# A change to a kernel

A Trainium2 kernel in Tile. Each change is traced through the code before it is run; then its result is given, and at the end why.

## The inputs

From the reference program:

~~~python
D_MODEL = 2048
BATCH = 1
SEQ = 256
DEPTH = 1
MIX_WIDTH = D_MODEL
ATTN_WIDTH = MIX_WIDTH // 2
LRU_WIDTH = MIX_WIDTH - ATTN_WIDTH
HEAD_DIM = 64
N_Q_HEADS = ATTN_WIDTH // HEAD_DIM
N_KV_HEADS = 4
Q_PER_KV = N_Q_HEADS // N_KV_HEADS
WINDOW = 128
BLOCK = 128
ROPE_THETA = 10000.0
LRU_BLOCK = 64
N_LRU_BLOCKS = LRU_WIDTH // LRU_BLOCK
CONV_WIDTH = 4
CONV_PAD_LEFT = 2
CONV_PAD_RIGHT = CONV_WIDTH - 1 - CONV_PAD_LEFT
LRU_C = 8.0
PEER_HEADS = 8
PEER_QDIM = 256
PEER_HALF = PEER_QDIM // 2
N_KEYS = 128
N_EXPERTS = N_KEYS * N_KEYS
PEER_TOPK = 16
PEER_CHUNK = 128
EPS = 1e-6
NEG = -1e30
Q_COLS = N_Q_HEADS * HEAD_DIM
KV_COLS = N_KV_HEADS * HEAD_DIM
IN_COLS = Q_COLS + 2 * KV_COLS + 2 * LRU_WIDTH
MLA_HEADS = 8
Q_LORA = 512
KV_LORA = 512
QK_NOPE = 128
QK_ROPE = 64
V_DIM = 128
Q_BLOCK = 128
DIL_HEADS = 8
DIL_DIM = 128
DIL_PATTERNS = ((128, 1), (512, 4), (2048, 16))
DIL_BLOCK = 64
N_BRANCH = 2
D_FF = -(-8 * D_MODEL // (3 * 256)) * 256
RMS_EPS = 1e-6
def setup_inputs(seed=0):
    out = dict(first_inputs(seed))
    for name, value in second_inputs(seed + 1).items():
        if name != "x":
            out[name + "_2"] = value
    return out
def setup_inputs(seed=0):
    import zlib
    import numpy as np
    out = dict(_drawn_inputs(seed))
    spreads = {}
    factors = {'sink': 8.0,
     'fwd_ba': 8.0,
     'fwd_bx': 8.0,
     'bwd_ba': 8.0,
     'bwd_bx': 8.0,
     'g_attn_out': 4.418,
     'g_lru_out': 5.018,
     'g_ffn': 8.0,
     'g_mix_2': 2.932,
     'b_gate_2': 8.0,
     'g_cq_2': 8.0,
     'g_ckv_2': 6.142,
     'g_q_nope_2': 8.0,
     'g_q_rope_2': 8.0,
     'g_k_nope_2': 8.0,
     'g_k_rope_2': 8.0,
     'g_q_dil_2': 8.0,
     'g_k_dil_2': 8.0,
     'g_ffn_2': 5.591}
    for name, (base, spread) in spreads.items():
        noise = np.random.default_rng([zlib.crc32(name.encode()), seed]).standard_normal(out[name].shape)
        drawn = base * np.exp(spread * noise) if base else spread * noise
        out[name] = __import__('jax').numpy.asarray(drawn.astype(out[name].dtype))
    for name, factor in factors.items():
        out[name] = (out[name] * factor).astype(out[name].dtype)
    return out
~~~

## The kernel

This version passes the check below. Parts that the changes do not touch are left out, as marked.

~~~python
from contextlib import ExitStack, contextmanager
import numpy as np
import concourse.bacc as bacc
import concourse.bass as bass
import concourse.tile as tile
from concourse import mybir
from concourse._compat import with_exitstack
from concourse.bass_utils import run_bass_kernel_spmd
# ... lines 9 to 14 stand in the diff
ALU = mybir.AluOpType
AX = mybir.AxisListType
P = 128
T = 256
D = 2048
EPS = 1e-6
WB = 4
NEG = -1e30
# ... lines 23 to 29 left out
for _n, _w in _VECS:
    VO[_n] = _o
    _o += _w
NV = _o
_ROWS = [("sink", 16), ("g_qr", 64), ("g_kr", 64), ("g_final", 2048), ("b_gate", 4096)]
RO = {}
_o = 0
for _n, _w in _ROWS:
# ... lines 38 to 43 stand in the diff
    V, S, G, TE = nc.vector, nc.scalar, nc.gpsimd, nc.tensor
    def pool(name, bufs=1, space=None, stack=ctx):
        kw = {"space": space} if space is not None else {}
        return stack.enter_context(tc.tile_pool(name=name, bufs=bufs, **kw))
    const = pool("const")
    wp = pool("wp")
    xp = pool("xp")
    pp = pool("pp", 8, bass.MemoryType.PSUM)
    dp = pool("dp", 1, bass.MemoryType.DRAM)
    sm = pool("sm", 2)
    def bank(name="bk"):
        tg, nb = {"lin": ("lin", 3), "tp": ("tp", 2), "sc": ("sc", 2), "z": ("sc", 2)}.get(name, ("x", 1))
        return pp.tile([P, 512], F32, tag=tg, name=name, bufs=nb)
    def small(shape, name, dt=F32, bufs=2):
        return sm.tile(shape, dt, tag=name, name=name, bufs=bufs)
# ... lines 59 to 61 left out
    ones = const.tile([P, 1], F32, tag="ones", name="ones")
    G.memset(ones, 1.0)
    vec = const.tile([P, NV], F32, tag="vec", name="vec")
    S.dma_start(vec, A["vecs"])
    rope = const.tile([P, 2, 2, 64], F32, tag="rope", name="rope")
    S.dma_start(rope, A["rope"])
    rows = const.tile([P, 144], F32, tag="rows", name="rows")
    S.dma_start(rows, A["rows"][0:144].partition_broadcast(P))
    sinkp = const.tile([P, 16], F32, tag="sinkp", name="sinkp")
    V.tensor_copy(sinkp.rearrange("p (g e j) -> p g e j", e=2, j=2),
                  rows[:, 0:16].rearrange("p (g j e) -> p g e j", e=2, j=2))
# ... lines 73 to 84 stand in the diff
            for c in range(0, 1024, step):
                r, q = raw[:, e * 1024 + c:e * 1024 + c + step], slice(c, c + step)
                S.activation(h[:, q], r, AF.Copy)
                V.tensor_sub(l[:, q], r, h[:, q].bitcast(F32))
# ... lines 89 to 94 stand in the diff
        TE.matmul(ps, lhsT=xl, rhs=wh, start=False, stop=stop)
    def linear(w, n, xt, kts, kbase=0, before=None):
        ps = [bank("lin"), bank("lin")]
        for kt in kts:
            if before is not None:
                before(kt)
            wh, wl = wtile(w[n, kt], 512 if before is not None and kt == kts[0] else 2048)
            for e, tt in ((0, 0), (0, 1), (1, 0), (1, 1)):
                for k in (2 * e, 2 * e + 1):
                    xh, xl = xt(4 * (kt - kbase) + k)
                    t = slice(tt * P, (tt + 1) * P)
                    mm3(ps[tt], xh[:, t], xl[:, t], wh[k], wl[k],
                        kt == kts[0] and k == 0, kt == kts[-1] and k == 3)
        return ps
    def split(ps, hi, lo, g):
        if g is None:
            S.activation(hi, ps, AF.Copy)
            V.tensor_tensor(lo, ps, hi.bitcast(F32), op=ALU.subtract)
        else:
            S.activation(hi, ps, AF.Copy, scale=g)
            V.scalar_tensor_tensor(lo, ps, g, hi.bitcast(F32), op0=ALU.mult, op1=ALU.subtract)
    def tsplit(src, st, j0, n, gcol):
        for j in range(j0, j0 + n, 2):
            ps = bank("tp")
            for jj in range(2):
                for tt in range(2):
                    TE.transpose(ps[:, jj * T + tt * P:jj * T + (tt + 1) * P], src(tt, j + jj), ident)
# ... lines 122 to 124 left out
    def rsqrt(dst, src, n, scale):
        v = small([P, n], f"rs_v{n}")
        i = small([P, n], f"rs_i{n}", I32)
        t = small([P, n], f"rs_t{n}")
        V.tensor_scalar(v, src, scale, EPS, op0=ALU.mult, op1=ALU.add)
        V.tensor_scalar(i, v.bitcast(I32), 1, None, op0=ALU.logical_shift_right)
        V.tensor_scalar(dst.bitcast(I32), i, -1, 0x5F3759DF, op0=ALU.mult, op1=ALU.add)
        for _ in range(3):
            V.tensor_tensor(t, dst, dst, op=ALU.mult)
            V.scalar_tensor_tensor(t, t, -0.5, v, op0=ALU.mult, op1=ALU.mult)
            V.scalar_tensor_tensor(dst, t, 1.5, dst, op0=ALU.add, op1=ALU.mult)
    def junk():
        return small([P, 512], "junk", mybir.dt.bfloat16, bufs=1)
    def sqt():
        return small([P, 512], "sqt", bufs=2)
    def chunk_sq(dst, n):
        for tt in range(2):
            S.activation(junk(), xs[:, tt, n * 512:(n + 1) * 512], AF.Square,
                         accum_out=dst[:, tt, n:n + 1])
    class St:
        def __init__(self, pl, n, name):
# ... lines 146 to 148 left out
            while k < n:
                m = min(8, n - k)
                if m == 8:
                    self.t.append((pl.tile([P, 8, T], F32R, tag="st", name=name + "h"),
                                   pl.tile([P, 8, T], F32R, tag="st", name=name + "l"), 0))
                else:
                    b = pl.tile([P, 8, T], F32R, tag="st", name=name)
                    self.t.append((b, b, 4))
# ... lines 157 to 163 left out
    def rope_apply(dst1, dst2, x, sc, tt, H):
# ... lines 165 to 178 left out
    b1, s1 = ExitStack(), ExitStack()
# ... lines 180 to 183 left out
    maskb = ap_.tile([P, 2, T], F32, tag="mask", name="mask", bufs=1)
# ... lines 185 to 189 left out
        for tt in range(2):
# ... lines 191 to 201 left out
    S.activation(ey, ab, AF.Exp, scale=-1.0)
    den = lp.tile([P, 16], F32, tag="sp_d", name="sp_d")
    V.tensor_scalar(den, ey, 2.0, None, op0=ALU.add)
    V.reciprocal(den, den)
    V.tensor_tensor(ey, ey, den, op=ALU.mult)
    V.tensor_tensor(den, ey, ey, op=ALU.mult)
# ... lines 208 to 210 left out
        V.tensor_tensor(ser, ser, den, op=ALU.mult)
        V.tensor_scalar(ser, ser, 1.0 / (2 * k + 1), None, op0=ALU.add)
    V.tensor_tensor(ser, ser, ey, op=ALU.mult)
    V.tensor_scalar(ab, lam, -1.0, 0.0, op0=ALU.mult, op1=ALU.max)
    spc = lp.tile([P, 16], F32, tag="spc", name="spc")
    V.scalar_tensor_tensor(spc, ser, 2.0, ab, op0=ALU.mult, op1=ALU.add)
# ... lines 217 to 221 left out
    def lru_half(c, ps):
        xr = [None, None]
        for tt in range(2):
# ... lines 225 to 245 left out
        for d in range(2):
            rt = lp.tile([P, 4, T], F32, tag="rt", name="rt")
# ... lines 248 to 276 left out
            af, uf = a.rearrange("p a t -> p (a t)"), it.rearrange("p a t -> p (a t)")
# ... lines 278 to 287 left out
        lru_half(c, linear(WIN, c, xt, range(4), before=load_x if c == 0 else None))
    yl = St(stp, 8, "yl")
    ssl = small([P, 2, 2], "ssl")
    for c in range(2):
        ps = linear(WIN, 2 + c, xt, range(4))
        xg = []
        for tt in range(2):
# ... lines 295 to 315 left out
        V.tensor_reduce(ssl[:, :, c], sst[:, 0:16].rearrange("p (a b) -> p a b", a=2)[:, :, 0:4],
                        axis=AX.X, op=ALU.add)
    ssl1 = small([P, 2], "ssl1")
    V.tensor_reduce(ssl1, ssl, axis=AX.X, op=ALU.add)
    rl = small([P, 2], "rl")
    rsqrt(rl, ssl1, 2, 1.0 / 1024)
    ps = linear(WIN, 4, xt, range(4))
# ... lines 323 to 325 left out
    for tt in range(2):
# ... lines 327 to 357 left out
    def attn1(c, f, tt, qT):
# ... lines 359 to 361 left out
        for e in range(2):
            ps = bank("sc")
            b = slice(e * 64, e * 64 + 64)
            for j in range(2):
                TE.matmul(ps[:, j * T:(j + 1) * T], lhsT=qT[b, 2 * f + j, tt * P:(tt + 1) * P],
                          rhs=kT[b, g, :], start=True, stop=True)
            V.tensor_tensor(s[:, 2 * e:2 * e + 2, :], ps.rearrange("p (a t) -> p a t", a=2),
                            maskb[:, tt, :].unsqueeze(1).to_broadcast([P, 2, T]), op=ALU.add)
        nm = small([P, 4], "nm1")
        V.tensor_reduce(nm, s, axis=AX.X, op=ALU.max)
        sk = sinkp[:, h0:h0 + 4]
        V.tensor_tensor(nm, nm, sk, op=ALU.max)
        V.tensor_scalar(nm, nm, -1.0, None, op0=ALU.mult)
        l = small([P, 4], "l1")
        for h in range(4):
            S.activation(s[:, h, :], s[:, h, :], AF.Exp, bias=nm[:, h:h + 1], accum_out=l[:, h:h + 1])
        e = small([P, 4], "e1")
        V.tensor_tensor(e, sk, nm, op=ALU.add)
        S.activation(e, e, AF.Exp)
        V.tensor_tensor(l, l, e, op=ALU.add)
        ob = bank("ob")
# ... lines 383 to 386 left out
        for j in range(2):
            xh, xl = ya(h0 // 2 + j)
            t = slice(tt * P, (tt + 1) * P)
            split(ob[:, j * P:(j + 1) * P], xh[:, t], xl[:, t], vcol("g_attn", h0 // 2 + j))
        for j in range(2):
            TE.matmul(ob[:, T:T + 1], lhsT=sq[:, j * P:(j + 1) * P], rhs=ones, start=j == 0, stop=j == 1)
        V.tensor_copy(ssa[:, tt, g:g + 1], ob[:, T:T + 1])
    for c in range(2):
        ps = linear(WIN, 5 + c, xt, range(4))
        qsb = []
        for tt in range(2):
# ... lines 398 to 400 left out
            qsb.append(q)
        qT = ap_.tile([P, 4, T], F32, tag="qT", name="qT", bufs=2)
        for j in range(0, 4, 2):
            tp = bank("tp")
            for jj in range(2):
                for tt in range(2):
                    TE.transpose(tp[:, jj * T + tt * P:jj * T + (tt + 1) * P],
                                 qsb[tt][:, 2 * (j + jj):2 * (j + jj) + 2, :].rearrange("p a d -> p (a d)"),
                                 ident)
            S.activation(qT[:, j:j + 2, :], tp.rearrange("p (a t) -> p a t", a=2), AF.Copy, scale=0.125)
# ... lines 411 to 413 left out
    ssa1 = small([P, 2], "ssa1")
    V.tensor_reduce(ssa1, ssa, axis=AX.X, op=ALU.add)
    ra = small([P, 2], "ra")
    rsqrt(ra, ssa1, 2, 1.0 / 1024)
    def resid(n, ps, r):
        for tt in range(2):
            x = xs[:, tt, n * 512:(n + 1) * 512]
            if r is None:
                V.tensor_tensor(x, ps[tt], x, op=ALU.add)
            else:
                V.scalar_tensor_tensor(x, ps[tt], r[:, tt:tt + 1], x, op0=ALU.mult, op1=ALU.add)
    for n in range(4):
        resid(n, linear(A["w_out"], n, yl, range(2, 4), 2), rl)
    ss1 = small([P, 2, 4], "ssx")
    x1t = St(stp, 16, "x1t")
    for n in range(4):
        resid(n, linear(A["w_out"], n, ya, range(0, 2)), ra)
        tsplit(lambda tt, j: xs[:, tt, j * P:(j + 1) * P], x1t, 4 * n, 4, lambda j: vcol("g_ffn", j))
        chunk_sq(ss1, n)
    ss1s = small([P, 2], "ss2")
    V.tensor_reduce(ss1s, ss1, axis=AX.X, op=ALU.add)
# ... lines 435 to 450 stand in the diff
    for n in range(4):
        ps = linear(A["w_pq"], n, x1t, range(4))
        qs = []
        for tt in range(2):
            q = rq.tile([P, 512], F32, tag="rq", name="rq", bufs=2)
            S.activation(q, ps[tt], AF.Copy, scale=r1[:, tt:tt + 1])
            qs.append(q)
        qT = rq.tile([P, 4, T], F32, tag="rqT", name="rqT", bufs=1)
        for j in range(0, 4, 2):
            tp = bank("tp")
            for jj in range(2):
                for tt in range(2):
                    TE.transpose(tp[:, jj * T + tt * P:jj * T + (tt + 1) * P],
                                 qs[tt][:, (j + jj) * P:(j + jj + 1) * P], ident)
            S.activation(qT[:, j:j + 2, :], tp.rearrange("p (a t) -> p a t", a=2), AF.Copy)
        for tt in range(2):
            ps = bank("sc")
            for j in range(4):
                TE.matmul(ps[:, j * P:(j + 1) * P], lhsT=qT[:, j, tt * P:(tt + 1) * P],
                          rhs=subk[:, 4 * n + j, :], start=True, stop=True)
            V.tensor_copy(ssb[tt][:, 4 * n:4 * n + 4, :], ps.rearrange("p (a k) -> p a k", a=4))
    r2p.close()
    low0 = tc.cur_priority
    low = [low0 + 200000]
    tc.cur_priority = low[0]
    @contextmanager
    def prompt():
        low[0] = tc.cur_priority
        tc.cur_priority = low0
# ... lines 480 to 524 stand in the diff
                                op=ALU.mult)
                V.tensor_reduce(kf[:, h, :], eq, axis=AX.X, op=ALU.add)
            dec.append(kf)
        ps = bank("sc")
        with prompt():
            for j, a in enumerate((g, dec[0], dec[1])):
                TE.transpose(ps[:, j * P:(j + 1) * P], a.rearrange("p a b -> p (a b)"), ident)
        t = slice(tt * P, (tt + 1) * P)
        V.tensor_copy(gT[:, t], ps[:, 0:P])
        V.tensor_copy(i1T[:, t], ps[:, P:2 * P])
# ... lines 535 to 550 stand in the diff
                    with prompt():
                        for m, g in enumerate((gTh, gT)):
                            S.activation(og[:, m, :], o1[:, k, :], AF.Copy, scale=g[:, t + k:t + k + 1])
                        TE.matmul(ps[:, (k - k0) * T:(k - k0 + 1) * T], lhsT=oh[:, k, :],
                                  rhs=og.rearrange("p a b -> p (a b)"), start=True, stop=True)
                pv = ps.rearrange("p (k m i) -> p m i k", k=2, m=2)
                gh = gp.tile([P, P, 2], F32, tag="gh", name="gh", bufs=2)
# ... lines 558 to 565 stand in the diff
        ps = linear(A["u"], n, x1t, range(4))
        act = []
        for tt in range(2):
            a = up.tile([P, 512], F32, tag="act", name="act", bufs=2)
            S.activation(a, ps[tt], AF.Gelu_apprx_tanh, scale=r1[:, tt:tt + 1])
            act.append(a)
        aT = up.tile([P, 4, T], F32, tag="actT", name="actT", bufs=2)
        for j in range(0, 4, 2):
            tp = bank("tp")
            for jj in range(2):
                for tt in range(2):
# ... lines 577 to 583 stand in the diff
    stp = pool("st2", 8, stack=s2)
    v1 = ExitStack()
    vp = pool("vph", 2, stack=v1)
    gfb = vp.tile([P, D], F32, tag="gfb", name="gfb", bufs=1)
    o = RO["g_final"][0]
    nc.sync.dma_start(gfb, A["rows"][o:o + D].partition_broadcast(P))
    acc = [[None] * 2 for _ in range(4)]
# ... lines 591 to 630 stand in the diff
    rf, rm, r12 = small([P, 2], "rf"), small([P, 2], "rm"), small([P, 2], "r12")
    for c in range(4):
        chunk_sq(ssp, c)
    V.tensor_reduce(sp1, ssp, axis=AX.X, op=ALU.add)
    rsqrt(rf, sp1, 2, 1.0 / D)
    for c in range(4):
        cs = slice(c * 512, (c + 1) * 512)
        for tt in range(2):
            V.scalar_tensor_tensor(xs[:, tt, cs], xs[:, tt, cs], rf[:, tt:tt + 1], gfb[:, cs],
                                   op0=ALU.mult, op1=ALU.mult)
        chunk_sq(ssq, c)
    V.tensor_reduce(sq1, ssq, axis=AX.X, op=ALU.add)
# ... lines 643 to 648 stand in the diff
    mq = pool("attn2", 1, stack=a2)
    mix[0] = mq
    SgD = dp.tile([2, 8, P, 512], F32, tag="sgd", name="sgd")
    W2 = A["w_in2"]
    def trans(src, n, dst, scale=1.0):
        for j in range(0, n, 2):
            m = min(2, n - j)
            tp = bank("tp")
            for jj in range(m):
                for tt in range(2):
                    TE.transpose(tp[:, jj * T + tt * P:jj * T + (tt + 1) * P], src(tt, j + jj), ident)
            S.activation(dst[:, j:j + m, :], tp[:, 0:m * T].rearrange("p (a t) -> p a t", t=T),
                         AF.Copy, scale=scale)
    def headnorm(ps, H, hd, r):
        n = H * hd
        ss = small([P, 2, H], f"hss{H}")
        for tt in range(2):
            sq = sqt()
            S.activation(sq[:, 0:n], ps[tt], AF.Square, scale=r[:, tt:tt + 1])
            V.tensor_reduce(ss[:, tt, :], sq[:, 0:n].rearrange("p (h d) -> p h d", d=hd), axis=AX.X, op=ALU.add)
        rn = small([P, 2, H], f"hrn{H}")
        rsqrt(rn.rearrange("p a b -> p (a b)"), ss.rearrange("p a b -> p (a b)"), 2 * H, 1.0 / hd)
        res = []
        for tt in range(2):
            y = mp.tile([P, 512], F32, tag="hn", name="hn", bufs=3)[:, 0:n].rearrange(
                "p (h d) -> p h d", d=hd)
            V.scalar_tensor_tensor(y, ps[tt].rearrange("p (h d) -> p h d", d=hd), r[:, tt:tt + 1],
                                   rn[:, tt, :].unsqueeze(2).to_broadcast([P, H, hd]),
                                   op0=ALU.mult, op1=ALU.mult)
            res.append(y)
        return res
    def heads4(ps, c, dst, r, g):
        y = headnorm(ps, 4, P, r)
        trans(lambda tt, j: y[tt][:, j, :], 4, dst[:, 4 * c:4 * c + 4, :], vcol(g))
    def attn_out(s, l, order, vv, st, h0, tt):
        ob = bank("ob")
        softmax_out(s, l, 4, lambda h, kk: vv[:, kk, (h0 + order[h]) * P:(h0 + order[h] + 1) * P],
                    lambda h: ob[:, order[h] * P:(order[h] + 1) * P])
        xh, xl = st.cols(h0, 4)
        t = slice(tt * P, (tt + 1) * P)
        split(ob.rearrange("p (h t) -> p h t", t=P), xh[:, :, t], xl[:, :, t], None)
    def gate(n):
        ps = linear(W2, 8 + n, y1t, range(4))
        bb = mp.tile([P, 512], F32, tag="bb", name="bb", bufs=1)
        o = RO["b_gate"][0] + n * 512
        nc.sync.dma_start(bb, A["rows"][o:o + 512].partition_broadcast(P))
        for tt in range(2):
            z = mp.tile([P, 512], F32, tag="z", name="z", bufs=2)
            V.scalar_tensor_tensor(z, ps[tt], r12[:, tt:tt + 1], bb, op0=ALU.mult, op1=ALU.add)
            S.activation(z, z, AF.Tanh, scale=0.5)
# ... lines 699 to 706 left out
    for c in range(2):
        ps = linear(W2, 4 + c, y1t, range(4))
        for tt in range(2):
            S.activation(vd[:, tt, c * 512:(c + 1) * 512], ps[tt], AF.Copy, scale=r12[:, tt:tt + 1])
    obt = St(stp, 8, "obt")
    for h0 in (0, 4):
        for tt in range(2):
            s = mq.tile([P, 4, T], F32, tag="s2", name="s2", bufs=2)
            for j in range(2):
                bias = mq.tile([P, 2, T], F32, tag="bias", name="bias", bufs=1)
                nc.sync.dma_start(bias, A["bias"][tt, :, h0 + 2 * j:h0 + 2 * j + 2, :])
                ps = bank("sc")
# ... lines 719 to 733 left out
        ps = linear(W2, n, y1t, range(4))
# ... lines 735 to 737 left out
        for tt in range(2):
# ... lines 739 to 760 left out
    for tt in range(2):
# ... lines 762 to 765 left out
    for tt in range(2):
# ... lines 767 to 780 left out
    for tt in range(2):
# ... lines 782 to 784 left out
    va = mq.tile([P, 2, 1024], F32, tag="v2", name="va")
    for c in range(2):
        ps = linear(A["w_ukv"], 2 + c, ckvt, range(1))
        for tt in range(2):
# ... lines 789 to 795 left out
        for tt in range(2):
# ... lines 797 to 820 left out
    for n in range(4):
        pb = linear(A["w_ob"], n, obt, range(2))
        yb = []
        for tt in range(2):
# ... lines 825 to 827 left out
            V.scalar_tensor_tensor(y.rearrange("p a b -> p (a b)"), g, 1.0, pb[tt], op0=ALU.add, op1=ALU.mult)
            yb.append(y)
        pa = linear(A["w_oa"], n, oat, range(2))
        for tt in range(2):
            g = mp.tile([P, 512], F32, tag="z", name="sg", bufs=2)
            nc.sync.dma_start(g, SgD[tt, n])
            V.scalar_tensor_tensor(g, g, 1.0, pa[tt], op0=ALU.add, op1=ALU.mult)
            y = yb[tt].rearrange("p a b -> p (a b)")
            V.tensor_tensor(y, y, g, op=ALU.add)
        tsplit(lambda tt, j: yb[tt][:, j % 4, :], yt, 4 * n, 4, lambda j: 0.5)
    ss3 = small([P, 2, 4], "ssx")
# ... lines 839 to 843 left out
    ss3s = small([P, 2], "ss2")
    V.tensor_reduce(ss3s, ss3, axis=AX.X, op=ALU.add)
    r3 = small([P, 2], "r3")
    rsqrt(r3, ss3s, 2, 1.0 / D)
    m2.close()
    f2 = ExitStack()
    fp = pool("ffn", 1, stack=f2)
    for lo_, hi_ in ((0, 6), (6, 11)):
        at = {}
        for i in range(lo_, hi_):
            pg = linear(A["w_gu"], i, x3t, range(4))
            sil = []
            for tt in range(2):
                z = fp.tile([P, 512], F32, tag="sil", name="sil", bufs=3)
                S.activation(z, pg[tt], AF.Silu, scale=r3[:, tt:tt + 1])
                sil.append(z)
# ... lines 860 to 862 left out
            a = fp.tile([P, 8, T], F32R, tag="at", name="at", bufs=6)
            for j in range(4):
                at[4 * i + j] = (a[:, j, :], a[:, 4 + j, :])
            for j in range(0, 4, 2):
                tp = bank("tp")
                for jj in range(2):
                    for tt in range(2):
                        TE.transpose(tp[:, jj * T + tt * P:jj * T + (tt + 1) * P],
                                     sil[tt][:, (j + jj) * P:(j + jj + 1) * P], ident)
                split(tp.rearrange("p (a t) -> p a t", a=2), a[:, j:j + 2, :], a[:, 4 + j:6 + j, :], None)
        for n in range(4):
            ps = linear(A["w_dn"], n, at.__getitem__, range(lo_, hi_))
            resid(n, ps, None)
            if hi_ == 11:
                for tt in range(2):
                    c = slice(n * 512, (n + 1) * 512)
                    nc.sync.dma_start(out[tt, :, c], xs[:, tt, c])
    f2.close()
    s2.close()
def _tiles(w):
    k, n = w.shape
    return np.ascontiguousarray(
        w.reshape(k // 512, 4, P, n // 512, 512).transpose(3, 0, 2, 1, 4)).reshape(
            n // 512, k // 512, P, 2048)
def _consts():
    inv = (10000.0 ** (-np.arange(32) / 32)).astype(np.float32)
    ang = np.arange(T, dtype=np.float32)[:, None] * inv[None, :]
    rope = np.stack([np.tile(np.cos(ang), 2), np.tile(np.sin(ang), 2)], axis=1).astype(np.float32)
    d = np.abs(np.arange(T)[:, None] - np.arange(T)[None, :])
    mask = np.where(d <= 128, 0.0, NEG).astype(np.float32)
    n = (d <= 64).astype(np.float64) + (d % 4 == 0) + (d % 16 == 0)
    slopes = 2.0 ** -np.arange(1, 9)
    with np.errstate(divide="ignore"):
        lc = np.where(n > 0, np.log(n), 0.0)
    bias = np.where(n[None] > 0, -slopes[:, None, None] * d[None] + lc[None], NEG).astype(np.float32)
# ... lines 898 to 904 stand in the diff
        return a.reshape(-1, P).T
    i = {k: np.asarray(v) for k, v in i.items()}
    i = {k: (v if k in ("x", "g_final") else v[0]) for k, v in i.items()}
    A = _consts()
    A["x"] = i["x"].reshape(2, P, D)
    w = i["w_in"]
    A["w_in"] = _tiles(np.concatenate([w[:, 2560:3584], w[:, 1536:2560], w[:, 1024:1536], w[:, :1024]], axis=1))
    A["w_out"] = _tiles(i["w_out"])
    A["gw"] = np.ascontiguousarray(np.stack(
        [i[n].reshape(8, 2, 64, 64).transpose(1, 2, 0, 3) for n in ("fwd_wa", "fwd_wx", "bwd_wa", "bwd_wx")],
        axis=2))
    v = {
        "g_mix": col(i["g_mix"]), "conv_w": col(i["conv_w"]), "conv_b": col(i["conv_b"]),
        "lru_b": np.concatenate([col(i[n]) for n in ("fwd_ba", "fwd_bx", "bwd_ba", "bwd_bx")], axis=1),
        "lam": np.concatenate([col(i["fwd_lam"]), col(i["bwd_lam"])], axis=1),
# ... lines 920 to 925 left out
    A["vecs"] = np.ascontiguousarray(np.concatenate([v[n] for n, _ in _VECS], axis=1))
    A["rows"] = np.concatenate([i["sink"], i["g_q_rope_2"], i["g_k_rope_2"], i["g_final"], i["b_gate_2"]])
    A["w_pq"] = _tiles(i["w_pq"])
    A["subk"] = np.ascontiguousarray(np.stack([i["sub_k1"], i["sub_k2"]], axis=1).transpose(3, 0, 1, 2)).reshape(P, 16, P)
    A["u"] = np.ascontiguousarray(
# ... lines 931 to 933 left out
    A["w_in2"] = _tiles(np.concatenate([w[:, 1088:4160], w[:, :1024], w[:, 4160:]], axis=1))
    w_kr = w[:, 1024:1088].reshape(16, P, 64).transpose(1, 0, 2)
    A["w_kr"] = np.ascontiguousarray(np.concatenate([w_kr, w_kr], axis=2)).reshape(P, 2048)
    w = i["w_uq_2"].reshape(512, 8, 192)
    A["w_uq"] = _tiles(np.concatenate([w[:, :, :128].reshape(512, 1024), w[:, :, 128:].reshape(512, 512)], axis=1))
    w = i["w_ukv_2"].reshape(512, 8, 256)
    A["w_ukv"] = _tiles(np.concatenate([w[:, :, :128].reshape(512, 1024), w[:, :, 128:].reshape(512, 1024)], axis=1))
    for n, s in (("w_oa", "w_o_mla_2"), ("w_ob", "w_o_dil_2"), ("w_o", "w_o_2"), ("w_gu", "w_gate_up_2"),
                 ("w_dn", "w_down_2")):
        A[n] = _tiles(i[s])
    return A
def kernel(**inputs):
    A = _layout(inputs)
    nc = bacc.Bacc("TRN2", target_bir_lowering=False, num_devices=1)
    aps, arr = {}, {}
    for n, a in A.items():
        a = np.ascontiguousarray(a)
        arr[f"in_{n}_dram"] = a
        aps[n] = nc.dram_tensor(f"in_{n}_dram", a.shape, mybir.dt.from_np(a.dtype), kind="ExternalInput").ap()
# ... lines 953 to 956 left out
    return np.asarray(r.results[0]["out_0_dram"]).reshape(1, T, D)
~~~

## The check

Each version is built for the chip and then run in the instruction-level simulator with its race detector on. The run must end, and the outputs must be finite and agree with the reference within bounds. A version can fail by a data race, a semaphore race, a deadlock, NaN or inf, wrong values, a read of memory that it has not written, or a refusal by the build. The simulator fills memory that was never written with NaN and refuses most reads of bytes that still belong to an earlier tile. Tile gives a tile its slot at its first write; tiles of one tag take their slots in the order in which the code first writes them, while other ready work may be reordered; a deadlock over slots is found when the kernel is built. The race detector takes semaphore waits and drains, with what follows from them, as order. Queue order serves between TensorE's matmuls and transposes, except in the row-tile case below; on another engine it does not order a compute instruction's write after an earlier compute instruction's read, whatever the distance. It also counts as data races, when nothing orders them, two engines on one PSUM bank and 32-partition quadrant, reads included; two matmuls from different row tiles of one tiling mode into one bank and quadrant; and two Pool instructions in which different Q7 cores both read or both write the same 16 partitions, the cores being counted from each operand's start partition. A wait on an engine's compute instruction covers its earlier compute instructions. Most reads of SBUF or PSUM bytes last written under another tensor's name are refused, padding included.

## Change 1, to the kernel above

~~~diff
--- before.py
+++ after.py
@@ -9,6 +9,7 @@
 from concourse.masks import make_identity
 F32 = mybir.dt.float32
 F32R = mybir.dt.float32r
+BF16 = mybir.dt.bfloat16
 I32 = mybir.dt.int32
 U32 = mybir.dt.uint32
 AF = mybir.ActivationFunctionType
@@ -38,6 +39,10 @@
     RO[_n] = (_o, _w)
     _o += _w
 NR = _o
+NA, NB, NC = 40, 31, 31
+CAPA, CAP0, CAP1 = NA * 128, (NA + NB) * 128, (NA + NB + NC) * 128
+NL = NA + NB + NC
+NOWHERE = 127 * 128
 @with_exitstack
 def tile_kernel(ctx: ExitStack, tc: tile.TileContext, A, out):
     nc = tc.nc
@@ -73,12 +78,16 @@
     def vcol(name, j=0):
         o = VO[name] + j
         return vec[:, o:o + 1]
-    def wtile(src, step=2048):
+    def wtile(src, step=2048, rows=None):
         raw = wp.tile([P, 2048], F32, tag="raw", name="raw", bufs=3)
-        for c in range(0, 2048, step):
-            nc.sync.dma_start(raw[:, c:c + step], src[:, c:c + step])
+        if rows is not None:
+            gather(raw, src, rows)
+        else:
+            for c in range(0, 2048, step):
+                nc.sync.dma_start(raw[:, c:c + step], src[:, c:c + step])
+        return halves(raw, min(step, 1024))
+    def halves(raw, step):
         hi, lo = [], []
-        step = min(step, 1024)
         for e in range(2):
             h = wp.tile([P, 1024], F32R, tag="whi", name="whi", bufs=WB)
             l = wp.tile([P, 1024], F32R, tag="wlo", name="wlo", bufs=WB)
@@ -89,6 +98,9 @@
             hi += [h[:, 0:512], h[:, 512:1024]]
             lo += [l[:, 0:512], l[:, 512:1024]]
         return hi, lo
+    def gather(dst, src, rows):
+        G.indirect_dma_start(out=dst, out_offset=None, in_=src,
+                             in_offset=bass.IndirectOffsetOnAxis(ap=rows, axis=0))
     def mm3(ps, xh, xl, wh, wl, start, stop):
         TE.matmul(ps, lhsT=xh, rhs=wh, start=start, stop=False)
         TE.matmul(ps, lhsT=xh, rhs=wl, start=False, stop=False)
@@ -435,16 +447,26 @@
     r1 = small([P, 2], "r1")
     rsqrt(r1, ss1s, 2, 1.0 / D)
     b1.close()
-    ActD = dp.tile([32, P, 1024], F32, tag="actd", name="actd")
-    GD = dp.tile([8, 32, P, P], F32, tag="gd", name="gd")
+    AG = dp.tile([129 * P, 512], F32, tag="ag", name="ag")
+    AGv = AG.rearrange("(i p) (e a t) -> p i e a t", p=P, e=2, a=2)
+    AG2 = AG.rearrange("r (e c) -> (r e) c", e=2)
+    lists = ExitStack()
+    xl_ = lists.enter_context(tc.tile_pool(name="lists", bufs=1, side="right"))
+    idv = xl_.tile([P, NL], U32, tag="idv", name="idv")
+    idg = xl_.tile([P, NL], U32, tag="idg", name="idg")
+    unc = xl_.tile([P, 2, P], F32, tag="unc", name="unc")
+    nunc = xl_.tile([P, 1], I32, tag="nunc", name="nunc")
     u1 = ExitStack()
     up = pool("uph", 2, stack=u1)
     r1p = ExitStack()
     rp = pool("route", 1, stack=r1p)
     r2p = ExitStack()
     iota = rp.tile([P, P], F32, tag="iota", name="iota")
+    gT, gTh, i1T, i2T = [rp.tile([P, T], F32, tag=n, name=n) for n in ("gT", "gTh", "i1T", "i2T")]
     nc.sync.dma_start(iota, A["iota"])
-    ssb = [rp.tile([P, 16, P], F32, tag=f"ssb{tt}", name="ssb") for tt in range(2)]
+    r4p = ExitStack()
+    rt = pool("rtmp", 1, stack=r4p)
+    ssb = [rt.tile([P, 16, P], F32, tag=f"ssb{tt}", name="ssb") for tt in range(2)]
     rq = pool("rq", 1, stack=r2p)
     subk = rq.tile([P, 16, P], F32, tag="subk", name="subk")
     nc.sync.dma_start(subk, A["subk"])
@@ -480,45 +502,42 @@
         yield
         tc.cur_priority = low[0]
     def top16(val, idx, src, w):
-        t = rp.tile([P, w], F32, tag=f"t16_{w}", name="t16", bufs=2)
+        t = rt.tile([P, w], F32, tag=f"t16_{w}", name="t16", bufs=2)
         V.max(val[:, 0:8], src)
         V.max_index(idx[:, 0:8], val[:, 0:8], src)
         V.match_replace(t, val[:, 0:8], src, -3.0e38)
         V.max(val[:, 8:16], t)
         V.max_index(idx[:, 8:16], val[:, 8:16], t)
-    r3p = ExitStack()
-    gp = pool("gates", 1, stack=r3p)
-    gT, gTh, i1T, i2T = [rp.tile([P, T], F32, tag=n, name=n) for n in ("gT", "gTh", "i1T", "i2T")]
     for tt in range(2):
-        v16 = rp.tile([P, 16, 16], F32, tag="v16", name="v16")
-        x16 = rp.tile([P, 16, 16], U32, tag="x16", name="x16")
+        v16 = rt.tile([P, 16, 16], F32, tag="v16", name="v16")
+        x16 = rt.tile([P, 16, 16], U32, tag="x16", name="x16")
         for hh in range(16):
             top16(v16[:, hh, :], x16[:, hh, :], ssb[tt][:, hh, :], P)
-        xf = rp.tile([P, 16, 16], F32, tag="xf", name="xf")
+        xf = rt.tile([P, 16, 16], F32, tag="xf", name="xf")
         V.tensor_copy(xf, x16)
-        sc = rp.tile([P, 8, 16], F32, tag="rsc", name="rsc")
-        sel = rp.tile([P, 8, 16], U32, tag="sel", name="sel")
+        sc = rt.tile([P, 8, 16], F32, tag="rsc", name="rsc")
+        sel = rt.tile([P, 8, 16], U32, tag="sel", name="sel")
         for h in range(8):
-            cand = rp.tile([P, 16, 16], F32, tag="cand", name="cand", bufs=2)
+            cand = rt.tile([P, 16, 16], F32, tag="cand", name="cand", bufs=2)
             V.tensor_tensor(cand, v16[:, 2 * h, :].unsqueeze(2).to_broadcast([P, 16, 16]),
                             v16[:, 2 * h + 1, :].unsqueeze(1).to_broadcast([P, 16, 16]), op=ALU.add)
             top16(sc[:, h, :], sel[:, h, :], cand.rearrange("p a b -> p (a b)"), 256)
-        g = rp.tile([P, 8, 16], F32, tag="gate", name="gate")
+        g = rt.tile([P, 8, 16], F32, tag="gate", name="gate")
         V.tensor_tensor(g, sc, sc[:, :, 0:1].to_broadcast([P, 8, 16]), op=ALU.subtract)
         S.activation(g, g, AF.Exp)
-        gs = rp.tile([P, 8], F32, tag="gsum", name="gsum")
+        gs = rt.tile([P, 8], F32, tag="gsum", name="gsum")
         V.tensor_reduce(gs, g, axis=AX.X, op=ALU.add)
         V.reciprocal(gs, gs)
         V.tensor_tensor(g, g, gs.unsqueeze(2).to_broadcast([P, 8, 16]), op=ALU.mult)
         dec = []
         for half, op, c in ((0, ALU.logical_shift_right, 4), (1, ALU.bitwise_and, 15)):
-            ai = rp.tile([P, 8, 16], U32, tag="seli", name="seli", bufs=2)
+            ai = rt.tile([P, 8, 16], U32, tag="seli", name="seli", bufs=2)
             V.tensor_scalar(ai, sel, c, None, op0=op)
-            af = rp.tile([P, 8, 16], F32, tag="self", name="self", bufs=2)
+            af = rt.tile([P, 8, 16], F32, tag="self", name="self", bufs=2)
             V.tensor_copy(af, ai)
-            kf = rp.tile([P, 8, 16], F32, tag=f"kf{half}", name="kf")
+            kf = rt.tile([P, 8, 16], F32, tag=f"kf{half}", name="kf")
             for h in range(8):
-                eq = rp.tile([P, 16, 16], F32, tag="eq", name="eq", bufs=2)
+                eq = rt.tile([P, 16, 16], F32, tag="eq", name="eq", bufs=2)
                 V.tensor_tensor(eq, af[:, h, :].unsqueeze(2).to_broadcast([P, 16, 16]),
                                 iota[:, 0:16].unsqueeze(1).to_broadcast([P, 16, 16]), op=ALU.is_equal)
                 V.tensor_tensor(eq, eq, xf[:, 2 * h + half, :].unsqueeze(1).to_broadcast([P, 16, 16]),
@@ -535,16 +554,23 @@
         V.tensor_copy(i2T[:, t], ps[:, 2 * P:3 * P])
         V.tensor_copy(gTh[:, t].bitcast(F32R), gT[:, t])
         V.tensor_tensor(gT[:, t], gT[:, t], gTh[:, t], op=ALU.subtract)
+    r4p.close()
+    r3p = ExitStack()
+    gp = pool("gates", 1, stack=r3p)
+    used = rp.tile([P, 2, P], F32, tag="used", name="used")
+    zr = gp.tile([P, 8, P], F32, tag="oh1", name="zr", bufs=2)
+    G.memset(zr[:, 0:4], 0.0)
+    S.dma_start(AG[0:P, :], zr[:, 0:4].rearrange("p a b -> p (a b)"))
     for c in range(8):
-        gsb = gp.tile([P, P, 32], F32, tag="gsb", name="gsb", bufs=1)
-        for t0 in range(0, 32, 4):
+        gsb = gp.tile([P, P, 32], F32, tag="gsb", name="gsb", bufs=2)
+        for t0 in range(0, 32, 8):
             t = 32 * c + t0
-            io = iota.unsqueeze(1).to_broadcast([P, 4, P])
-            oh = gp.tile([P, 4, P], F32R, tag="oh2", name="oh2", bufs=2)
-            V.tensor_tensor(oh, io, i2T[:, t:t + 4].unsqueeze(2).to_broadcast([P, 4, P]), op=ALU.is_equal)
-            o1 = gp.tile([P, 4, P], F32, tag="oh1", name="oh1", bufs=2)
-            V.tensor_tensor(o1, io, i1T[:, t:t + 4].unsqueeze(2).to_broadcast([P, 4, P]), op=ALU.is_equal)
-            for k0 in range(0, 4, 2):
+            io = iota.unsqueeze(1).to_broadcast([P, 8, P])
+            oh = gp.tile([P, 8, P], F32R, tag="oh2", name="oh2", bufs=2)
+            V.tensor_tensor(oh, io, i2T[:, t:t + 8].unsqueeze(2).to_broadcast([P, 8, P]), op=ALU.is_equal)
+            o1 = gp.tile([P, 8, P], F32, tag="oh1", name="oh1", bufs=2)
+            V.tensor_tensor(o1, io, i1T[:, t:t + 8].unsqueeze(2).to_broadcast([P, 8, P]), op=ALU.is_equal)
+            for k0 in range(0, 8, 2):
                 ps = bank("sc")
                 for k in range(k0, k0 + 2):
                     og = gp.tile([P, 2, P], F32R, tag="og", name="og", bufs=3)
@@ -558,8 +584,117 @@
                 with prompt():
                     S.activation(gh, pv[:, 0], AF.Copy)
                     V.tensor_tensor(gsb[:, :, t0 + k0:t0 + k0 + 2], gh, pv[:, 1], op=ALU.add)
-        S.dma_start(GD[c].rearrange("g p f -> p g f"), gsb.rearrange("p (g i) t -> p g (i t)", i=4))
+        t0 = c % 4 * 32
+        S.dma_start(AGv[:, 1:129, c // 4, 1, t0:t0 + 32], gsb)
+        if t0 == 0:
+            V.tensor_reduce(used[:, c // 4, :], gsb, axis=AX.X, op=ALU.max)
+        else:
+            um = gp.tile([P, P], F32, tag="um", name="um")
+            V.tensor_reduce(um, gsb, axis=AX.X, op=ALU.max)
+            V.tensor_tensor(used[:, c // 4, :], used[:, c // 4, :], um, op=ALU.max)
     r3p.close()
+    kp = pool("places", 1, stack=r1p)
+    tri = kp.tile([P, 2, P], F32, tag="tri", name="tri")
+    nc.sync.dma_start(tri, A["tri"])
+    trib = kp.tile([P, 2, P], BF16, tag="trib", name="trib")
+    V.tensor_copy(trib, tri)
+    iota1 = kp.tile([P, P], F32, tag="iota1", name="iota1")
+    V.tensor_scalar(iota1, iota, 1.0, None, op0=ALU.add)
+    pidx = kp.tile([P, 1], F32, tag="pidx", name="pidx")
+    nc.sync.dma_start(pidx, A["pidx"])
+    def kt_(name, n=1, dt=F32, bufs=1):
+        return kp.tile([P, n, P], dt, tag=name, name=name, bufs=bufs)
+    def ranks(m, n, tot):
+        mb = kt_(f"mb{n}", n, BF16)
+        V.tensor_copy(mb, m)
+        ps = bank("sc")
+        with prompt():
+            for e in range(2):
+                TE.matmul(ps[:, e * n * P:(e + 1) * n * P], lhsT=trib[:, e, :],
+                          rhs=mb.rearrange("p n k -> p (n k)"), start=True, stop=True)
+        pv = ps[:, 0:2 * n * P].rearrange("p (e n k) -> p e n k", e=2, n=n)
+        r = kt_(f"rk{n}", n)
+        for i in range(n):
+            cs = kt_("colsum")[:, 0, :]
+            V.tensor_copy(cs, pv[:, 1, i])
+            V.tensor_tensor_scan(tot[:, i, :], iota1, cs, 0.0, op0=ALU.bypass, op1=ALU.add)
+            V.tensor_tensor(r[:, i, :], tot[:, i, :], cs, op=ALU.subtract)
+        V.tensor_tensor(r, r, pv[:, 0], op=ALU.add)
+        return r
+    V.tensor_scalar(used, used, 0.0, None, op0=ALU.is_gt)
+    inA, totA = kt_("ina"), kt_("tota")
+    V.tensor_tensor(inA[:, 0, :], used[:, 0, :], used[:, 1, :], op=ALU.mult)
+    rA = ranks(inA, 1, totA)
+    V.scalar_tensor_tensor(inA, rA, float(CAPA), inA, op0=ALU.is_lt, op1=ALU.mult)
+    nA = kp.tile([P, 1], F32, tag="na", name="na")
+    V.tensor_scalar(nA, totA[:, 0, P - 1:P], float(CAPA), None, op0=ALU.min)
+    rest, totR = kt_("rest", 2), kt_("totr", 2)
+    V.tensor_tensor(rest, used, inA.to_broadcast([P, 2, P]), op=ALU.subtract)
+    rR = ranks(rest, 2, totR)
+    place = kt_("place", 2)
+    V.scalar_tensor_tensor(place[:, 0, :], rR[:, 0, :], nA[:, 0:1], rest[:, 0, :], op0=ALU.add, op1=ALU.mult)
+    V.tensor_tensor(rA, rA, inA, op=ALU.mult)
+    V.tensor_tensor(place[:, 0, :], place[:, 0, :], rA[:, 0, :], op=ALU.add)
+    V.scalar_tensor_tensor(place[:, 0, :], place[:, 0, :], float(NOWHERE), used[:, 0, :],
+                           op0=ALU.subtract, op1=ALU.mult)
+    V.scalar_tensor_tensor(place[:, 1, :], rR[:, 1, :], float(CAP0 - NOWHERE), rest[:, 1, :],
+                           op0=ALU.add, op1=ALU.mult)
+    V.tensor_scalar(place, place, float(NOWHERE), None, op0=ALU.add)
+    for tt, (m, cap) in enumerate(((used, CAP0), (rest, CAP1))):
+        V.scalar_tensor_tensor(unc[:, tt, :], place[:, tt, :], float(cap), m[:, tt, :],
+                               op0=ALU.is_ge, op1=ALU.mult)
+    us = kp.tile([P, 1], F32, tag="us", name="us")
+    V.tensor_reduce(us, unc.rearrange("p a b -> p (a b)"), axis=AX.X, op=ALU.add)
+    usb = kp.tile([P, 1], BF16, tag="usb", name="usb")
+    V.tensor_copy(usb, us)
+    ps = bank("sc")
+    with prompt():
+        TE.matmul(ps[:, 0:1], lhsT=trib[:, 1, :], rhs=usb, start=True, stop=True)
+    V.tensor_scalar(nunc, ps[:, 0:1], 16384.0, None, op0=ALU.min)
+    pli = kt_("pli", 2, I32)
+    V.tensor_copy(pli, place)
+    lane, blk = kt_("lane", 2), kt_("blk", 2)
+    for dst, op, c in ((lane, ALU.bitwise_and, 127), (blk, ALU.logical_shift_right, 7)):
+        ti = kt_("ti", 2, I32)
+        V.tensor_scalar(ti, pli, c, None, op0=op)
+        V.tensor_copy(dst, ti)
+    N0 = NA + NB
+    ps = bank("x")
+    o0 = ps[:, 0:2 * N0].rearrange("p (m b) -> p m b", m=2)
+    o1 = ps[:, 2 * N0:2 * NL].rearrange("p (m b) -> p m b", m=2)
+    J = 8
+    def bc(x, j, n):
+        return x[:, j:j + J].unsqueeze(2).to_broadcast([P, J, n])
+    for j in range(0, P, J):
+        ln = []
+        for tt in range(2):
+            l = kp.tile([P, J, P], BF16, tag="ln", name="ln", bufs=3)
+            V.tensor_tensor(l, iota.unsqueeze(1).to_broadcast([P, J, P]), bc(lane[:, tt, :], j, P),
+                            op=ALU.is_equal)
+            ln.append(l)
+        b1 = kp.tile([P, J, NL], BF16, tag="b1", name="b1", bufs=2)
+        for tt, (a, b) in enumerate(((0, N0), (N0, NL))):
+            V.tensor_tensor(b1[:, :, a:b], iota[:, a:b].unsqueeze(1).to_broadcast([P, J, b - a]),
+                            bc(blk[:, tt, :], j, b - a), op=ALU.is_equal)
+        bb = kp.tile([P, 2, J, NL], BF16, tag="bb2", name="bb2", bufs=2)
+        with prompt():
+            S.activation(bb[:, 0], b1, AF.Copy, scale=pidx[:, 0:1])
+        V.tensor_tensor(bb[:, 1], b1, bc(iota1, j, NL), op=ALU.mult)
+        with prompt():
+            for i in range(J):
+                f = dict(start=j + i == 0, stop=j + i == P - 1)
+                TE.matmul(o0, lhsT=ln[0][:, i, :], rhs=bb[:, :, i, 0:N0], **f)
+                TE.matmul(o1, lhsT=ln[1][:, i, :], rhs=bb[:, :, i, N0:NL], **f)
+    ids = kp.tile([P, 2, NL], F32, tag="ids", name="ids")
+    V.tensor_copy(ids[:, :, 0:N0], o0)
+    V.tensor_copy(ids[:, :, N0:NL], o1)
+    idf = kp.tile([P, NL], F32, tag="idf", name="idf")
+    V.scalar_tensor_tensor(idf, ids[:, 1, :], 128.0, ids[:, 0, :], op0=ALU.mult, op1=ALU.add)
+    V.tensor_scalar(ids[:, 0, :], idf, -128.0, 0.0, op0=ALU.add, op1=ALU.max)
+    V.tensor_copy(idv, ids[:, 0, :])
+    V.tensor_scalar(idf[:, NA:], idf[:, NA:], 2.0, None, op0=ALU.mult)
+    V.tensor_scalar(idf[:, N0:], idf[:, N0:], 1.0, None, op0=ALU.add)
+    V.tensor_copy(idg, idf)
     r1p.close()
     tc.cur_priority = low0
     for n in range(32):
@@ -577,7 +712,8 @@
                     TE.transpose(tp[:, jj * T + tt * P:jj * T + (tt + 1) * P],
                                  act[tt][:, (j + jj) * P:(j + jj + 1) * P], ident)
             S.activation(aT[:, j:j + 2, :], tp.rearrange("p (a t) -> p a t", a=2), AF.Copy)
-        S.dma_start(ActD[n], aT.rearrange("p a t -> p (a t)"))
+        for tt in range(2):
+            S.dma_start(AGv[:, 4 * n + 1:4 * n + 5, tt, 0, :], aT[:, :, tt * P:(tt + 1) * P])
     u1.close()
     s1.close()
     s2 = ExitStack()
@@ -591,40 +727,87 @@
     for c, tags in enumerate((("tp", "tp"), ("sc", "sc"), ("lin", "lin"), ("lin", "x"))):
         for tt in range(2):
             acc[c][tt] = bank(tags[tt])
-    def vblock(b, hh, hl, vh, vl, cs):
+    VE = A["v"].rearrange("b p d -> (b p) d")
+    RA = list(range(NA))
+    RB = sorted(range(NA, NL), key=lambda b: (b - NA) % NB * 2 + (b >= NA + NB))
+    order = sorted([((i + 0.5) / (NA - 2), b) for i, b in enumerate(RA[:-2])] +
+                   [((i + 0.5) / len(RB), b) for i, b in enumerate(RB)])
+    order = [b for _, b in order] + RA[-2:]
+    def tiles_of(b):
+        return (0, 1) if b < NA else (0,) if b < NA + NB else (1,)
+    def gated(ag, n):
+        h = vp.tile([P, 4, P], F32, tag="vh", name="vh", bufs=1)[:, 0:n]
+        av = ag[:, 0:n * 256].rearrange("p (n a t) -> p n a t", a=2, t=P)
+        V.tensor_tensor(h, av[:, :, 0], av[:, :, 1], op=ALU.mult)
+        hh = vp.tile([P, 4, P], F32R, tag="vhh", name="vhh", bufs=4)[:, 0:n]
+        S.activation(hh, h, AF.Copy)
+        hl = vp.tile([P, 4, P], F32R, tag="vhl", name="vhl", bufs=4)[:, 0:n]
+        V.tensor_tensor(hl, h, hh.bitcast(F32), op=ALU.subtract)
+        return hh, hl
+    got = {}
+    def prepare(b):
+        if b in got:
+            return
+        ag = vp.tile([P, 1024], F32, tag="vag", name="vag", bufs=3)
+        if b < NA:
+            bs = list(range(b, min(b + 2, NA)))
+            for i, x in enumerate(bs):
+                gather(ag[:, i * 512:(i + 1) * 512], AG, idg[:, x:x + 1])
+            hh, hl = gated(ag, 2 * len(bs))
+            for i, x in enumerate(bs):
+                got[x] = [(hh[:, 2 * i + tt], hl[:, 2 * i + tt]) for tt in range(2)]
+        else:
+            end = NA + NB if b < NA + NB else NL
+            bs = list(range(b, min(b + 4, end)))
+            for i, x in enumerate(bs):
+                gather(ag[:, i * 256:(i + 1) * 256], AG2, idg[:, x:x + 1])
+            hh, hl = gated(ag, len(bs))
+            for i, x in enumerate(bs):
+                got[x] = [(hh[:, i], hl[:, i])] * 2
+    fresh = [True, True]
+    def vblock(b, vh, vl, cs, stop=False):
         for c in cs:
+            for tt in tiles_of(b):
+                hh, hl = got[b][tt]
+                mm3(acc[c][tt], hh, hl, vh[c], vl[c], fresh[tt], stop)
+        for tt in tiles_of(b):
+            fresh[tt] = False
+    last = []
+    for i, b in enumerate(order):
+        prepare(b)
+        if i + 1 < len(order):
+            prepare(order[i + 1])
+        if i >= len(order) - 2:
+            break
+        vh, vl = wtile(VE, rows=idv[:, b:b + 1])
+        vblock(b, vh, vl, range(4))
+    for b in order[-2:]:
+        last.append((b, *wtile(VE, rows=idv[:, b:b + 1])))
+    more = nc.values_load(nunc[0:1, 0:1], min_val=0, max_val=16384)
+    with tc.If(more > 0):
+        with tc.For_i(0, P, 1) as k:
+            ag = vp.tile([P, 1024], F32, tag="vag", name="vag", bufs=3)
+            nc.sync.dma_start(ag[:, 0:512], AG[bass.ds(k * P + P, P), :])
+            gv = ag[:, 0:512].rearrange("p (e a t) -> p e a t", e=2, a=2)
+            u2 = small([P, 2], "u2")
+            V.tensor_copy(u2, unc[:, :, bass.ds(k, 1)].rearrange("p a b -> p (a b)"))
             for tt in range(2):
-                t = slice(tt * P, (tt + 1) * P)
-                mm3(acc[c][tt], hh[:, t], hl[:, t], vh[c], vl[c], b == 0, b == P - 1)
-    last = []
-    for gidx in range(32):
-        aT = vp.tile([P, 4, T], F32, tag="va", name="va")
-        nc.sync.dma_start(aT.rearrange("p a t -> p (a t)"), ActD[gidx])
-        gt = vp.tile([P, 8, 4, 32], F32, tag="vg", name="vg")
-        nc.sync.dma_start(gt.rearrange("p c i t -> p c (i t)"), GD[:, gidx].rearrange("c p f -> p c f"))
-        h = vp.tile([P, 4, T], F32, tag="vh", name="vh", bufs=1)
-        for i in range(4):
-            V.tensor_tensor(h[:, i, :].rearrange("p (c t) -> p c t", t=32),
-                            aT[:, i, :].rearrange("p (c t) -> p c t", t=32), gt[:, :, i, :], op=ALU.mult)
-        hh = vp.tile([P, 4, T], F32R, tag="vhh", name="vhh")
-        S.activation(hh, h, AF.Copy)
-        hl = vp.tile([P, 4, T], F32R, tag="vhl", name="vhl")
-        V.tensor_tensor(hl, h, hh.bitcast(F32), op=ALU.subtract)
-        for i in range(4):
-            b = 4 * gidx + i
-            vh, vl = wtile(A["v"][b])
-            if b < P - 2:
-                vblock(b, hh[:, i, :], hl[:, i, :], vh, vl, range(4))
-            else:
-                last.append((b, hh[:, i, :], hl[:, i, :], vh, vl))
+                V.tensor_scalar(gv[:, tt, 1, :], gv[:, tt, 1, :], u2[:, tt:tt + 1], None, op0=ALU.mult)
+            hh, hl = gated(ag, 2)
+            raw = wp.tile([P, 2048], F32, tag="raw", name="raw", bufs=3)
+            nc.sync.dma_start(raw, VE[bass.ds(k * P, P), :])
+            vh, vl = halves(raw, 1024)
+            for c in range(4):
+                for tt in range(2):
+                    mm3(acc[c][tt], hh[:, tt], hl[:, tt], vh[c], vl[c], False, False)
     gfm = small([P, 16], "gfm", bufs=1)
     V.tensor_tensor(gfm, vec[:, VO["g_final"]:VO["g_final"] + 16], vec[:, VO["g_mix_2"]:VO["g_mix_2"] + 16],
                     op=ALU.mult)
     ssp, ssq = small([P, 2, 4], "ssx"), small([P, 2, 4], "ssx")
     y1t = St(stp, 16, "y1t")
     for c in range(4):
-        for a in last:
-            vblock(*a, (c,))
+        for i, (b, vh, vl) in enumerate(last):
+            vblock(b, vh, vl, (c,), i == 1)
         resid(c, acc[c], None)
         tsplit(lambda tt, j: xs[:, tt, j * P:(j + 1) * P], y1t, 4 * c, 4, lambda j: gfm[:, j:j + 1])
     sp1, sq1 = small([P, 2], "ss2"), small([P, 2], "ssq1")
@@ -643,6 +826,7 @@
     rsqrt(rm, sq1, 2, 1.0 / D)
     V.tensor_tensor(r12, rf, rm, op=ALU.mult)
     v1.close()
+    lists.close()
     m2 = ExitStack()
     mp = pool("mix2", 1, stack=m2)
     a2 = ExitStack()
@@ -898,7 +1082,9 @@
     def tok(a):
         return np.ascontiguousarray(a.reshape((2, P) + a.shape[1:]).swapaxes(0, 1))
     iota = np.broadcast_to(np.arange(P, dtype=np.float32), (P, P)).copy()
-    return {"rope": tok(rope), "mask": tok(mask), "iota": iota,
+    tri = np.stack([np.triu(np.ones((P, P), np.float32), 1), np.ones((P, P), np.float32)], axis=1)
+    pidx = np.arange(P, dtype=np.float32)[:, None].copy()
+    return {"tri": tri, "pidx": pidx, "rope": tok(rope), "mask": tok(mask), "iota": iota,
             "bias": np.ascontiguousarray(bias.reshape(8, 2, P, T).transpose(1, 2, 0, 3))}
 def _layout(i):
     def col(a):
~~~

### Trace

1. The diff, hunk by hunk.
 - Constants: `BF16`, `NA, NB, NC = 40, 31, 31`, so CAPA = 5120, CAP0 = 71*128 = 9088, CAP1 = 102*128 = 13056, NL = 102, NOWHERE = 16256.
 - `wtile` gains `rows`. Its splitting half becomes `halves` (tags whi, wlo, `bufs=WB`), and `gather` is an indirect DMA on Pool.
 - DRAM tiles ActD and GD become AG `[129*P, 512]`, with views AGv and AG2. A right-side pool holds idv, idg, unc, nunc.
 - Routing temporaries move to pool rtmp, closed before gates. gT, gTh, i1T, i2T come right after iota in rp.
 - Gates: 8 tokens per step, gsb with two slots, a write into AGv, and `used` maxima.
 - New pool places: ranks, places, and a scatter by matmul into bank x.
 - Activations are stored to AGv.
 - The v phase has a gathered block order, `prepare`, `vblock`, a list `last`, and a runtime `If`/`For_i` overflow loop. Then `lists.close()` and inputs tri and pidx.

2. Pool nesting. The opens are up, rp, rtmp, rq. The closes are rq (`r2p`), rtmp (`r4p`), then gates opens and closes, and places opens on `r1p`. Every close takes the newest left-side pool, and the lists pool sits on the other side until after `v1.close()`. The name b1 is rebound only after its old object is finished with. Nothing fails here.

3. Space of the new pools. Gates is gsb 32 KiB, oh1 and oh2 8 KiB each, og 3 KiB, gh 2 KiB and um 0.5 KiB: about 53.5 KiB. Against the old 29 KiB that is growth of about 24.5 KiB, but the ssb tiles (16 KiB) and the cand, eq and t16 tiles have left. The v phase is vag 12, vh 2, vhh 8, vhl 8 and gfb 8, so 38 KiB. The old one was va 8, vg 8, vh 4, vhh 8, vhl 8 and gfb 8, so 44 KiB. The full total cannot be formed from the printed lines, and growth is small.

4. AG contents. Does each gathered row have a writer? Rows 0..127 get zeros from `zr[:, 0:4]`, 4*128 = 512 columns. AGv index i in 1..128 with e=1 gets gsb: c=0 writes a=0, t 0:32, c=3 writes a=0, t 96:128, and c=7 writes a=1, t 96:128. The e=0 half is written for n=0 at i=1..4 and for n=31 at i=125..128. All 129*128 rows used by the lists are covered, under one DRAM tile name. In AG2, row 2r+a should be token half a. AG's column order is `(e a t)`, with e=2 as written by `AG.rearrange("(i p) (e a t) -> p i e a t", p=P, e=2, a=2)`, and the first letter there is the token half, since the gate write is `AGv[:, 1:129, c // 4, 1, ...]`. So column is tt*256 + kind*128 + t. This corrects the labels above: the third axis is the token half and the fourth is the kind. AG2 row 2r+tt then holds act and gate of half tt, as `gated` reads them.

5. Places. For an expert used by both halves with rank below 5120, `place[:,0]` is its rank and `rest` is 0 in both halves. Others get rR + nA in half 0, or rR + 9088 in half 1. Unused ones get 16256, block 127, which neither `iota[:, 0:71]` nor `iota[:, 71:102]` matches. All integers up to 16384 are exact in float32, and pidx up to 127 and iota1 up to 128 are exact in BF16. The index arithmetic holds.

6. The scatter matmuls share one bank: o0 is columns 0..141, o1 is columns 142..203. Do their starts disturb each other? At j=0, i=0 the o0 matmul has start True, clears the bank's bits and sets columns 0..141. Next the o1 matmul, also with `start=j + i == 0`, clears the whole 2 KiB bank again, as the Trainium skill's PSUM page states for `first_mm`, and sets only columns 142..203. At i=1 the o0 matmul finds its bits clear and overwrites. The contribution of key 0 to o0 is gone; i=2..127 accumulate. Experts 0..127 placed in blocks 0..70 then keep idf = 0 and gather the zero row, so their share of the output disappears. No printed line restores it. On a chip this is a finite wrong result.

7. Gated slots (vhh, vhl, `bufs=4`). Live groups are one A pair, one B0 four, one B1 four, and the next prepared one: four at most. The final pair is b = 38, 39 and shares one group. The loop's `gated(ag, 2)` has free slots to take. That closes.

8. Weight halves across the overflow loop. `halves` runs `for e in range(2)`, each pass creating one whi and one wlo, so one `wtile` takes two slots of each tag. `WB = 4` is unchanged. In the middle of the order (i = 50), vblock follows its wtile at once, so slots return. The tail is `for b in order[-2:]: last.append((b, *wtile(...)))`. Block 38 takes two whi slots and block 39 the other two: 4 of 4, and the same for wlo.

9. Who releases them? Their last readers are `vblock(b, vh, vl, (c,), i == 1)` in `for c in range(4)`, after the loop. Between stands `vh, vl = halves(raw, 1024)` inside `tc.For_i`, which first-writes another whi and wlo. Can this write come earlier? Tiles of one tag are first written in code order, so it follows the last pair's writes. Can block 38's reads move ahead of the loop? They write `acc[c][tt]`, the same eight banks to which the loop's `mm3` adds, and come later in the code. The loop body is a unit inside the `If`. So the loop needs a whi slot that only post-loop matmuls free, and those matmuls must follow the loop. The runtime value of `more` does not matter, because the body is scheduled whether or not it is executed.

10. Does another slot exist? `wp` is one pool, both uses carry tag whi with `bufs=WB`, and e=0 of the loop alone already needs a fifth slot. In the earlier version the next whi write came in the `linear` calls after all of `last` had been consumed, so 4 sufficed there. The cycle has no exit.

11. Remaining places. raw has 3 slots, each freed by its `halves` reads. vag has 3 slots, freed by `gated`. Pool operands (memset, indirect DMA) are in SBUF or DRAM, and no VectorE line takes two PSUM inputs.

12. Weighing. Two faults stand. The slot cycle on whi/wlo around the overflow loop is certain on every schedule and is met while the kernel is built. The cleared bits in bank x matter only in a run that never begins. The forecast is a deadlock over slots, found by the build.

Verdict before the run: it deadlocks (chance of passing: 3 in 100).

### Result

The version deadlocked.

~~~text
DeadlockException: Deadlock detected!
Tile whi_14835 (needed by I-14808, BassTileConditionalBlock from kernel.py::787) is waiting for a slot of tag 'whi' (without tag= or offset=, a tile's tag is its name) of pool 'wp' (bufs=4); all of that tag's slots are held by whi_14774, whi_14778, whi_14786, whi_14790.
If the tiles on a line above must be live at the same time, raise bufs= for their tag or give some of them another tag.
  line 1140, in kernel: with tile.TileContext(nc, schedule_with_timeline_sim=True) as tc:
~~~

## Trying a fix

Steps 8 to 10 found it: `whi_14835`, wanted by conditional block I-14808, cannot join `whi_14774`, `whi_14778`, `whi_14786` and `whi_14790` in `wp` (bufs=4). The last two `wtile` calls must follow the loop. Step 6's second `start` in bank x needs a separate bank.

~~~diff
--- before.py
+++ after.py
@@ -662,5 +662,5 @@
     ps = bank("x")
     o0 = ps[:, 0:2 * N0].rearrange("p (m b) -> p m b", m=2)
-    o1 = ps[:, 2 * N0:2 * NL].rearrange("p (m b) -> p m b", m=2)
+    o1 = bank("sc")[:, 0:2 * NC].rearrange("p (m b) -> p m b", m=2)
     J = 8
     def bc(x, j, n):
@@ -782,6 +782,4 @@
         vh, vl = wtile(VE, rows=idv[:, b:b + 1])
         vblock(b, vh, vl, range(4))
-    for b in order[-2:]:
-        last.append((b, *wtile(VE, rows=idv[:, b:b + 1])))
     more = nc.values_load(nunc[0:1, 0:1], min_val=0, max_val=16384)
     with tc.If(more > 0):
@@ -801,4 +799,6 @@
                 for tt in range(2):
                     mm3(acc[c][tt], hh[:, tt], hl[:, tt], vh[c], vl[c], False, False)
+    for b in order[-2:]:
+        last.append((b, *wtile(VE, rows=idv[:, b:b + 1])))
     gfm = small([P, 16], "gfm", bufs=1)
     V.tensor_tensor(gfm, vec[:, VO["g_final"]:VO["g_final"] + 16], vec[:, VO["g_mix_2"]:VO["g_mix_2"] + 16],
~~~

Before the loop every `whi` and `wlo` reader is an earlier `vblock`, so the loop's two slots of each come free, and the final pair is written after it. `o1` gets 62 columns of an `sc` bank, whose two slots have only finished earlier readers. No SBUF is added. The remaining risk is a fault behind the build, such as in the runtime loop or the gathers; a pass is somewhat likelier than not. Chance of passing: 66 in 100.

The patched version stopped with an error in the simulator.

~~~text
ValueError: Out of bounds access - some indices were bigger than the bounds check: 16383. The first is 17839 as a uint32, in I-11435.
~~~

### A second try, on top of the first

The run shows the slot cycle gone: the build passed, and a fault it hid now shows. Index 17839 exceeds 16383, the last row of `VE`, so several experts were summed into one entry of `idv`. In `ranks`, `tensor_tensor_scan` with `op0=ALU.bypass` passes on its first operand `iota1` instead of the running state: `tot` becomes i+1+cs, and the rank i+1 plus the prefix within the column. Place 16 then collects keys 0 to 15, whose i+1 add up to 136; 128*136-128 is 17280, and 559 left for the partition numbers gives 17839. Place 15 reaches only 120*128-128 plus such a sum. The repair must carry the state: multiply it by one. `tri[:, 1, :]` already holds float32 ones, so `iota1` and space stay untouched; `ranks` serves both calls.

~~~diff
--- before.py
+++ after.py
@@ -618,5 +618,5 @@
             cs = kt_("colsum")[:, 0, :]
             V.tensor_copy(cs, pv[:, 1, i])
-            V.tensor_tensor_scan(tot[:, i, :], iota1, cs, 0.0, op0=ALU.bypass, op1=ALU.add)
+            V.tensor_tensor_scan(tot[:, i, :], tri[:, 1, :], cs, 0.0, op0=ALU.mult, op1=ALU.add)
             V.tensor_tensor(r[:, i, :], tot[:, i, :], cs, op=ALU.subtract)
         V.tensor_tensor(r, r, pv[:, 0], op=ALU.add)
~~~

With ones as first operand, `tot` is the running column sum, exact in float32, so ranks are distinct and each lane and block receives at most one expert; `idv` stays within 16383. `nA` becomes the true count, capped at 5120. No space or slot is added. Unproven is what follows the first gather: the overflow loop with its runtime offsets, races, and the final values. A pass is likelier than not. Chance of passing: 72 in 100.

The patched version passed the check.

The build passes with the tail moved, and with the scan alone changed since, the check passes. The patch cures both faults and gives up fetching the last pair before the loop. The bank split was not tested alone; nothing was run on a chip. "every `whi` and `wlo` reader is an earlier `vblock`" omits `mm3` in `linear` and the `V.tensor_sub` in `halves`, which reads `whi`. That the last two `wtile` calls "must follow the loop" is too strict: the message also names more `bufs` or another tag. The sum 136 assumes that each of the 16 keys has an expert at place 16.

## Why change 1 failed

When other tiles hold all of a tag's slots, a block that is scheduled as one unit must get its slots from readers that can run before it; here the only readers that could free them had to follow it. The message shows the held slots, and the order follows from the code. Before the change, once the last pair held its slots, nothing asked for `whi` until the `vblock` calls on `last` were done.

The second fault is in the values. A scan is a running sum only if `op0` carries the state into `op1`. With `ALU.bypass` the first operand goes on in its place, so ranks were not distinct and one entry summed several experts. That rule rests on the first try's index, which the arithmetic fits, and on the pass once the scan alone was changed. No such ranks existed before the change.

On a chip. The build stops while the instructions are being ordered, so no program exists and nothing reaches a chip.

The trace in hindsight. The forecast was right about the deadlock. Steps 8 to 10 decided it. Step 5's "The index arithmetic holds" is false: it took `tot` for a running sum without examining the `op0=ALU.bypass` of the scan, and the first try's run showed an index out of bounds. Step 6's fault, the `start` of `o1` clearing the bits of `o0` in one bank, was never run: the first build stopped, and both tries had the banks apart. It rests on the skill's PSUM page. Its "finite wrong result" leans on step 5: with the ranks as they were, place 16 without key 0 would still sum to 135, and 128*135-128 is past row 16383. Step 12 counted two faults where the scan made a third. No run printed shows whether the overflow loop's body was executed.

To carry over. When a change puts a runtime `If` or loop between tiles kept for later and their last readers, count the slots of each tag that the block asks for inside, with the kept tiles as held. Check also whether those readers can precede the block; they cannot, for instance, when both add to the same accumulators and the readers come later in the code. Before calling index arithmetic sound, work a scan through by hand for its first few elements, operators included.
